# A change to a kernel

A Trainium2 kernel in raw Bass. Each change is traced through the code before it is run; then its result is given, and at the end why.

## The inputs

From the reference program:

~~~python
D_MODEL = 2048
BATCH = 1
SEQ = 256
DEPTH = 1
MEM_LEN = 256
A_HEAD_DIM = 128
A_HEADS = D_MODEL // 256
A_KV_HEADS = A_HEADS // 4
A_GROUP = A_HEADS // A_KV_HEADS
WINDOW = 128
BLOCK = 128
N_BUCKETS = 32
MAX_DISTANCE = 128
B_HEADS = D_MODEL // 512
B_KEY_DIM = 64
B_VAL_DIM = 128
GATE_RANK = 16
GATE_TAU = 16.0
GLA_CHUNK = 16
C_WIDTH = D_MODEL // 4
C_BLOCKS = 4
C_BLOCK_DIM = C_WIDTH // C_BLOCKS
CONV_WIDTH = 4
CONV_LEFT = 2
LRU_C = 8.0
X_HEADS = 4
X_HEAD_DIM = D_MODEL // X_HEADS
D_FF = 4 * D_MODEL
EPS = 1e-6
NEG_INF = -1e30
A_Q = A_HEADS * A_HEAD_DIM
A_KV = A_KV_HEADS * A_HEAD_DIM
B_QK = B_HEADS * B_KEY_DIM
B_V = B_HEADS * B_VAL_DIM
SPLIT_SIZES = (A_Q, A_KV, A_KV, B_QK, B_QK, B_V, B_V, GATE_RANK, GATE_RANK, C_WIDTH, C_WIDTH)
D_IN = sum(SPLIT_SIZES)
D_MIX = A_Q + B_V + C_WIDTH
kernel_name = 'hymba_style_parallel_hybrid_encoder'
~~~

The reference program's inputs, by name, type and shape:

~~~text
x: float32 [1, 256, 2048]
mem: float32 [1, 256, 2048]
rel_bias: float32 [32, 8]
w_in: float32 [1, 2048, 4128]
w_out: float32 [1, 2048, 2048]
attn_sink: float32 [1, 8]
gla_w2_f: float32 [1, 16, 256]
gla_b2_f: float32 [1, 256]
gla_w2_b: float32 [1, 16, 256]
gla_b2_b: float32 [1, 256]
gla_norm: float32 [1, 512]
conv_w: float32 [1, 4, 512]
conv_b: float32 [1, 512]
lru_wa: float32 [1, 2, 4, 128, 128]
lru_ba: float32 [1, 2, 512]
lru_wx: float32 [1, 2, 4, 128, 128]
lru_bx: float32 [1, 2, 512]
lru_lambda: float32 [1, 2, 512]
xq: float32 [1, 2048, 2048]
xk: float32 [1, 2048, 2048]
xv: float32 [1, 2048, 2048]
xo: float32 [1, 2048, 2048]
w_up: float32 [1, 2048, 8192]
w_down: float32 [1, 8192, 2048]
norm_mix_pre: float32 [1, 2048]
norm_mix_post: float32 [1, 2048]
norm_mem: float32 [1, 2048]
norm_x_pre: float32 [1, 2048]
norm_x_post: float32 [1, 2048]
norm_ff_pre: float32 [1, 2048]
norm_ff_post: float32 [1, 2048]
~~~

## The kernel

This version passes the check below. Parts that the changes do not touch are left out, as marked.

~~~python
import math
from contextlib import ExitStack
import numpy as np
import concourse.bass as bass
from concourse import mybir
F32 = mybir.dt.float32
F32R = mybir.dt.float32r
U8 = mybir.dt.uint8
ALU = mybir.AluOpType
ACT = mybir.ActivationFunctionType
AX_X = mybir.AxisListType.X
P = 128
SEQ = 256
MEM = 256
D = 2048
D_IN = 4128
D_FF = 8192
TT = SEQ // P
KC = D // P
NB = 512
UPB = KC // 2
RING = 4
SETS = 4
EPS = 1e-6
A_HEADS, A_KV, A_DIM, WINDOW, N_BUCKETS = 8, 2, 128, 128, 32
B_HEADS, B_KEY, B_VAL, RANK, TAU = 4, 64, 128, 16, 16.0
C_BLKS, TAPS, CONV_LEFT, LRU_C = 4, 4, 2, 8.0
X_HEADS, X_DIM = 4, 512
COL_AQ, COL_AK, COL_BQ, COL_BV, COL_BG, COL_Z, COL_CX, COL_CY = 0, 1024, 1536, 2048, 2560, 3072, 3104, 3616
IN_BLOCKS = [COL_CX, COL_CY, COL_AK, COL_AQ, COL_AQ + NB, COL_BQ, COL_BV, COL_BG]
BLK_K, BLK_V, BLK_OUT, BLK_V_LAST, BLK_Q, BLK_XO, BLK_MLP = 8, 12, 15, 19, 20, 24, 28
QUARTERS = 4
U_OUT, U_Q, U_XO, U_MLP = UPB * BLK_OUT, UPB * BLK_Q, UPB * BLK_XO, UPB * BLK_MLP
UPQ = 8 * UPB
HALF = NB // 2
LEAD, PE_LEAD = UPB + 2, UPB
# ... lines 37 to 42 left out
N_ROWS = _at
REL = 2 * SEQ - 1
LEVELS = 8
def block_chunk(u):
    v = u - UPB * BLK_XO
    if 0 <= v < 2 * UPB:
        early = UPB - 2
        if v < 2 * early:
            return BLK_XO + v // early, v % early
        v -= 2 * early
        return BLK_XO + v // 2, early + v % 2
    return u // UPB, u % UPB
def v_block(n):
    return BLK_V + n if n < X_HEADS - 1 else BLK_V_LAST
def block_end(b):
    return UPB * (b + 1) - (2 if isinstance(b, int) and b == BLK_XO else 0)
def constants():
    ident = np.eye(P, dtype=np.float32)
# ... lines 61 to 71 left out
def build_program(nc, t, out):
    ctx = ExitStack()
    with ctx:
        def sb(name, shape, dt=F32):
            return ctx.enter_context(nc.sbuf_tensor(name, shape, dt))
        def sem(name):
            return ctx.enter_context(nc.semaphore(name))
# ... lines 79 to 85 left out
        M = sb("M", [P, 11264])
        Abuf = sb("Abuf", [P, 2048])
        ident = sb("ident", [P, P])
# ... lines 89 to 91 left out
        sm = sb("sm", [P, 64])
# ... lines 93 to 95 left out
        def view(tensor, at, *shape):
            n = math.prod(shape)
            v = tensor[:, at:at + n]
            if len(shape) == 1:
                return v
            names = "abc"[:len(shape)]
            return v.rearrange(f"p ({' '.join(names)}) -> p {' '.join(names)}", **dict(zip(names, shape)))
# ... lines 103 to 105 left out
        KT = view(KTr, 0, KC, MEM)
        mem_in = view(Vr, 0, TT, D)
# ... lines 108 to 113 left out
        qk = view(M, 3072, 4, 512)
# ... lines 115 to 139 left out
        def col(name, i):
            return prm[:, ROWS[name][0] + i:ROWS[name][0] + i + 1]
        gp = ctx.enter_context(nc.psum_tensor("gp", [P, 2, TT, NB], F32))
        tp = ctx.enter_context(nc.psum_tensor("tp", [P, 4, NB], F32))
        tpair = tp[:, :, :].rearrange("p (a b) (c n) -> p a (b c) n", a=2, c=2)
        toep = nc.dram_tensor("toep", [P * A_HEADS * REL], F32, kind="Internal").ap()
        raw_landed = [sem(f"raw_landed{i}") for i in range(RING)]
        hi_ready, lo_ready, unit_done = sem("hi_ready"), sem("lo_ready"), sem("unit_done")
        blk_evac = sem("blk_evac")
        sq_read = sem("sq_read")
        x_landed = [sem(f"x_landed{j}") for j in range(UPB)]
        mem_landed, ident_landed, rows_landed, wz_landed = (sem(n) for n in ("mem_landed", "ident_landed", "rows_landed", "wz_landed"))
        row0_landed = sem("row0_landed")
        rel_landed, masks_landed, sink_landed, w2_landed = (sem(n) for n in ("rel_landed", "masks_landed", "sink_landed", "w2_landed"))
        gatew_landed, toep_written, bias_landed = sem("gatew_landed"), sem("toep_written"), sem("bias_landed")
        x_again, gain_landed, out_stored = sem("x_again"), sem("gain_landed"), sem("out_stored")
        tab_set = sem("tab_set")
        tok1_gained = sem("tok1_gained")
        y_added, rp_final, y_scaled, y_sum = (sem(n) for n in ("y_added", "rp_final", "y_scaled", "y_sum"))
        pe_warm, z_raw, z_T = sem("pe_warm"), sem("z_raw"), sem("z_T")
        prm_T, prm_ready, rel_mm, rel_ready = sem("prm_T"), sem("prm_ready"), sem("rel_mm"), sem("rel_ready")
        xT, xT_hi, xT_lo = sem("xT"), sem("xT_hi"), sem("xT_lo")
        mT, mT_hi, mT_lo = sem("mT"), sem("mT_hi"), sem("mT_lo")
        wz_hi, wz_lo, z_mm, z_ready, zT_mm, zT_ready = (sem(n) for n in ("wz_hi", "wz_lo", "z_mm", "z_ready", "zT_mm", "zT_ready"))
        ssq_done, var_done, sd_done, rs_done = sem("ssq_done"), sem("var_done"), sem("sd_done"), sem("rs_done")
        blk_T, blk_copied = sem("blk_T"), sem("blk_copied")
        blk_half = sem("blk_half")
        lam_u, lam_e, lam_done = sem("lam_u"), sem("lam_e"), sem("lam_done")
        c_conv, c_gate, c_sig, c_tanh, c_a = (sem(n) for n in ("c_conv", "c_gate", "c_sig", "c_tanh", "c_a"))
        c_frac, c_root, c_scan, cy_gelu, oc_ready, oc_hi, oc_lo = (sem(n) for n in ("c_frac", "c_root", "c_scan", "cy_gelu", "oc_ready", "oc_hi", "oc_lo"))
        a_scores, a_max, a_exp, a_prob, a_T, a_PT, a_pv, a_out = (sem(n) for n in ("a_scores", "a_max", "a_exp", "a_prob", "a_T", "a_PT", "a_pv", "a_out"))
        a_PT2, oa_hi, oa_lo = sem("a_PT2"), sem("oa_hi"), sem("oa_lo")
        la_mm, la_t, la_ln, la_ready, sums0 = sem("la_mm"), sem("la_t"), sem("la_ln"), sem("la_ready"), sem("sums0")
        b_decay, b_prod, b_mm, b_AT = (sem(n) for n in ("b_decay", "b_prod", "b_mm", "b_AT"))
        b_sums, b_cross = sem("b_sums"), sem("b_cross")
        b_o, b_sq, b_var, b_sd, b_norm, b_silu, b_T, ob_hi, ob_lo = (sem(n) for n in ("b_o", "b_sq", "b_var", "b_sd", "b_norm", "b_silu", "b_T", "ob_hi", "ob_lo"))
        n_var, n_sd, n_x, n_T, n_hi, n_lo, n_ssq, n_var2, n_sd2 = (sem(n) for n in ("n_var", "n_sd", "n_x", "n_T", "n_hi", "n_lo", "n_ssq", "n_var2", "n_sd2"))
        q_T, q_copied, q_copied2, x_scores, x_max, x_exp, x_prob, x_T, x_PT, x_pv, x_hi, x_lo = (sem(n) for n in (
            "q_T", "q_copied", "q_copied2", "x_scores", "x_max", "x_exp", "x_prob", "x_T", "x_PT", "x_pv", "x_hi", "x_lo"))
        y_zero, h_sq, h_T, h_hi, h_lo, y_sq, y_out = (sem(n) for n in ("y_zero", "h_sq", "h_T", "h_hi", "h_lo", "y_sq", "y_out"))
        dve_step = sem("dve_step")
        DVE_TILES, POOL_TILES = ((0, 0), (1, 0), (2, 0), (3, 0), (3, 1)), ((0, 1), (1, 1), (2, 1))
        out_d = out.rearrange("(t p) d -> p t d", p=P)
        def store(engine, j, tok):
            engine.dma_start(out_d[:, tok, NB * j:NB * (j + 1)], Y[:, tok, NB * j:NB * (j + 1)]).then_inc(out_stored, 16)
        def half_bank(h):
            return tpair[:, h // 2 % 2, 2 * (h % 2):2 * (h % 2) + 2, :]
        block = ctx.enter_context(nc.Block())
        @block.sync
        def _(sp):
            def load_unit(w, row, column, u):
                sp.dma_start(raw[:, u % RING], w[bass.ds(row, 2 * P), bass.ds(column, NB)]
                             .rearrange("(k p) n -> p k n", p=P)).then_inc(raw_landed[u % RING], 16)
            def load_block(w, b, row, column):
                for c in range(UPB):
                    if not (isinstance(b, int) and UPB * b + c < RING):
                        sp.wait_ge(lo_ready, UPB * b + c - RING + 1)
                    load_unit(w, row + 2 * P * c, column, c)
            w_in = t["w_in"]
            x_d = t["x"].rearrange("(t p) d -> p t d", p=P)
            def load_x(h):
                sp.dma_start(x_in[:, :, HALF * h:HALF * (h + 1)], x_d[:, :, HALF * h:HALF * (h + 1)]).then_inc(x_landed[h], 16)
            for u, halves in enumerate(((0,), (1,), (2, 3), (4, 5))):
                for h in halves:
                    load_x(h)
                load_unit(w_in, 2 * P * u, IN_BLOCKS[0], u)
            for h in (6, 7):
                load_x(h)
            for c in range(RING, UPB):
                sp.wait_ge(lo_ready, c - RING + 1)
                load_unit(w_in, 2 * P * c, IN_BLOCKS[0], c)
            sp.dma_start(mem_in, t["mem"].rearrange("(t p) d -> p t d", p=P)).then_inc(mem_landed, 16)
            for b in range(1, 8):
                load_block(w_in, b, 0, IN_BLOCKS[b])
            for b0, w, blocks in ((BLK_K, t["xk"], 4), (BLK_V, t["xv"], 3), (BLK_OUT, t["w_out"], 4)):
                with sp.Fori(0, blocks) as n:
                    load_block(w, b0 + n, 0, n * NB)
            load_block(t["xv"], BLK_V_LAST, 0, 3 * NB)
            with sp.Fori(0, D // NB) as n:
                load_block(t["xq"], BLK_Q + n, 0, n * NB)
            for u in range(U_XO, U_XO + 2 * UPB):
                b, c = block_chunk(u)
                sp.wait_ge(lo_ready, u - RING + 1)
                load_unit(t["xo"], 2 * P * c, (b - BLK_XO) * NB, u)
            with sp.Fori(2, D // NB) as n:
# ... lines 225 to 230 left out
            for i, (j, tok) in enumerate(DVE_TILES):
                sp.wait_ge(y_out, i + 1)
                store(sp, j, tok)
            sp.wait_ge(out_stored, (len(DVE_TILES) + len(POOL_TILES)) * 16)
        @block.gpsimd
        def _(pool):
            pool.dma_start(rows[0:KC, :], t["norm_mix_pre"].rearrange("(r c) -> r c", c=P)).then_inc(row0_landed, 16)
            for name, (at, n) in list(ROWS.items())[1:]:
                pool.dma_start(Abuf[at:at + n, 0:P], t[name].rearrange("(r c) -> r c", c=P)).then_inc(rows_landed, 16)
            pool.dma_start(wz_raw, t["w_in"][:, COL_Z:COL_Z + 32].rearrange("(k p) n -> p k n", p=P)).then_inc(wz_landed, 16)
            pool.dma_start(onehot, t["onehot"]).then_inc(rel_landed, 16)
            pool.memset(rel_tab[:, :], -1e30).then_inc(tab_set, 1)
# ... lines 243 to 255 left out
            pool.wait_ge(c_gate, 4)
            pool.wait_ge(toep_written, 16)
            pool.dma_start(bias, bass.AP(toep.tensor, SEQ - 1 - P, [[A_HEADS * REL - 1, P], [REL, A_HEADS], [1, SEQ + P]])) \
                .then_inc(bias_landed, 16)
            pool.wait_ge(oc_ready, 1)
            pool.memset(sums[:, 1:3], 0.0).then_inc(sums0, 1)
            pool.wait_ge(ob_lo, 4)
            pool.wait_ge(oa_lo, 2)
            pool.dma_start(X, t["x"].rearrange("(t p) d -> p t d", p=P)).then_inc(x_again, 16)
            pool.dma_start(gain, t["norm_mix_post"].partition_broadcast(P)).then_inc(gain_landed, 16)
            pool.wait_ge(blk_evac, BLK_OUT + 4)
            pool.dma_start(gain, t["norm_x_post"].partition_broadcast(P)).then_inc(gain_landed, 16)
            pool.wait_ge(blk_evac, BLK_XO + 4)
# ... lines 269 to 276 left out
        def _(pe):
# ... lines 278 to 294 left out
            def transpose_block(src, pair, done, chunks=4):
                for i in range(chunks):
                    for tok in range(TT):
                        mm = pe.transpose(tpair[:, pair, i, tok * P:(tok + 1) * P], src[:, tok, i * P:(i + 1) * P], ident[:, :])
                mm.then_inc(done, 1)
            def transpose_half(src, h, tok, done):
                for i in range(2):
                    at = HALF * h + i * P
                    mm = pe.transpose(half_bank(h)[:, i, tok * P:(tok + 1) * P], src[:, tok, at:at + P], ident[:, :])
                if done is not None:
                    mm.then_inc(done, 1)
            def x_half(h):
                pe.wait_ge(x_landed[h], 16)
                if h >= 4:
                    pe.wait_ge(xT_lo, 2 * (h - 3))
                for tok in range(TT):
                    transpose_half(x_in, h, tok, xT if tok == TT - 1 else None)
            pe.wait_ge(ident_landed, 16)
            x_half(0)
            pe.wait_ge(row0_landed, 16)
            pe.transpose(tp[:, 3, 0:KC], rows[0:KC, :], ident[0:KC, 0:KC]).then_inc(prm_T, 1)
            x_half(1)
            def z_product():
                pe.wait_ge(wz_lo, 1)
                pe.wait_ge(prm_ready, 2)
                o = tp[0:2 * RANK, 0, 0:SEQ]
                for kc in range(KC):
                    wh, wl = (w[:, :, :].rearrange("p a b -> p (a b)")[:, kc * 32:(kc + 1) * 32] for w in (XBh, XBl))
                    pe.matmul(o, wh, XAh[:, kc, :], start=(kc == 0), stop=False)
                    pe.matmul(o, wh, XAl[:, kc, :], start=False, stop=False)
                    mm = pe.matmul(o, wl, XAh[:, kc, :], start=False, stop=(kc == KC - 1))
                mm.then_inc(z_mm, 1)
            def gates(i, s, kind):
                if i == 0:
                    pe.wait_ge(gatew_landed, 32)
                    pe.wait_ge(c_conv, 1)
                    pe.wait_ge(mT_lo, KC)
                else:
                    pe.wait_ge(c_sig, i)
                for g in range(C_BLKS):
                    mm = pe.matmul(tpair[:, 1, g, :], gate_w[:, kind, s * C_BLKS + g, :], xc[:, g, :], start=True, stop=True)
                mm.then_inc(c_gate, 1)
            def attn_scores(i):
                g, blk = i // 2, i % 2
                if i == 0:
                    pe.wait_ge(c_sig, 4)
                else:
                    pe.wait_ge(a_out, i)
                pe.wait_ge(blk_copied, 4 + g)
                for h in range(4):
                    mm = pe.matmul(tpair[:, 1, h, :], qT[:, 4 * g + h, blk * P:(blk + 1) * P], kT[:, g, :], start=True, stop=True)
                mm.then_inc(a_scores, 1)
            def attn_transpose(i):
                pe.wait_ge(a_prob, i + 1)
                for kt in range(2):
                    for h in range(4):
                        mm = pe.transpose(tp[:, 2 + kt, h * P:(h + 1) * P], Sb[:, h, kt * P:(kt + 1) * P], ident[:, :])
                mm.then_inc(a_T, 1)
            def attn_pv(i):
                g = i // 2
                pe.wait_ge(a_PT, i + 1)
                pe.wait_ge(a_PT2, i + 1)
                for kt in range(2):
                    mm = pe.matmul(tp[:, 2, :], av[:, kt, g * P:(g + 1) * P], PTb[:, kt, :], start=(kt == 0), stop=(kt == 1))
                mm.then_inc(a_pv, 1)
            def gla_level(lv):
                if lv is None:
                    pe.wait_ge(blk_copied, 6)
                else:
                    pe.wait_ge(b_prod, lv + 1)
                    pe.wait_ge(b_AT, lv + 1)
                for a in range(2):
                    for pair in range(2):
                        at = pair * SEQ
                        def part(hh, arr, tile):
                            return qk[B_KEY * hh:B_KEY * (hh + 1), arr, at + tile * P:at + (tile + 1) * P]
                        for d in range(2 if lv is not None and lv < LEVELS - 1 else 1):
                            for hh in range(2):
                                o = tp[:, hh, (2 * a + pair) * P:(2 * a + pair + 1) * P]
                                rs = slice(B_KEY * hh, B_KEY * (hh + 1))
                                if lv is None:
                                    mm = pe.matmul(o, bqk[rs, 2 + pair, a * P:(a + 1) * P], bqk[rs, pair, a * P:(a + 1) * P],
                                                   start=True, stop=True)
                                elif lv < LEVELS - 1:
                                    oq, q = (v.rearrange("p (m h s) -> p m h s", h=2, s=1 << lv)[:, :, 1 - d, :] for v in (o, part(hh, d, a)))
                                    mm = pe.matmul(oq, part(hh, 2 + d, a), q, start=True, stop=True)
                                else:
                                    mm = pe.matmul(o, part(hh, 2 + a, a), part(hh, a, 1 - a), start=True, stop=True)
                mm.then_inc(b_mm, 1)
            def gla_out():
                pe.wait_ge(b_AT, LEVELS)
                pe.wait_ge(b_cross, 1)
                pe.wait_ge(blk_evac, 7)
                for it in range(TT):
                    for h in range(B_HEADS):
                        pair, hh = h // 2, h % 2
                        o = tp[:, it, h * B_VAL:(h + 1) * B_VAL]
                        pe.matmul(o, ATd[:, hh, 2 * it + pair, :], bv[:, it, h * B_VAL:(h + 1) * B_VAL], start=True, stop=False)
                        mm = pe.matmul(o, ATx[:, hh, 2 * (1 - it) + pair, :], bv[:, 1 - it, h * B_VAL:(h + 1) * B_VAL],
                                       start=False, stop=True)
                mm.then_inc(b_o, 1)
            def cross_scores(n):
                pe.wait_ge(q_copied, n + 1)
                pe.wait_ge(q_copied2, n + 1)
                if n > 0:
                    pe.wait_ge(x_lo, 2 * n)
                for tok in range(TT):
                    for f in range(4):
                        mm = pe.matmul(tp[:, 2, tok * MEM:(tok + 1) * MEM], qx[:, f, tok * P:(tok + 1) * P], KT[:, 4 * n + f, :],
                                       start=(f == 0), stop=(f == 3))
                mm.then_inc(x_scores, 1)
            def cross_transpose(n):
                pe.wait_ge(x_prob, 2 * (n + 1))
                for mt in range(2):
                    for tok in range(TT):
                        mm = pe.transpose(tp[:, 3, mt * SEQ + tok * P:mt * SEQ + (tok + 1) * P], Px[:, tok, mt * P:(mt + 1) * P], ident[:, :])
                mm.then_inc(x_T, 1)
            def cross_pv(n):
                pe.wait_ge(x_PT, n + 1)
                for f in range(4):
                    for mt in range(2):
                        mm = pe.matmul(tpair[:, 1, f, :], Vt[:, mt, n * X_DIM + f * P:n * X_DIM + (f + 1) * P], PTx[:, mt, :],
                                       start=(mt == 0), stop=(mt == 1))
                mm.then_inc(x_pv, 1)
            def next_half(k, h):
                if h >= 4:
                    pe.wait_ge(n_lo, KC * k + 2 * (h - 3))
                for tok in range(TT):
                    pe.wait_ge(n_x, 16 * k + 2 * h + tok + 1)
                    transpose_half(X, h, tok, n_T if tok == TT - 1 else None)
            for u in range(U_MLP):
# ... lines 426 to 444 left out
                if u == 6:
                    pe.wait_ge(rows_landed, 16 * (len(ROWS) - 1))
                    pe.transpose(tp[:, 0, 0:N_ROWS], rows, ident[0:N_ROWS, 0:N_ROWS]).then_inc(prm_T, 1)
                if u == 7:
                    z_product()
                if u == 8:
                    pe.wait_ge(rel_landed, 32)
                    pe.matmul(tp[0:A_HEADS, 2, 0:REL], rel_tab[:, :], onehot, start=True, stop=True).then_inc(rel_mm, 1)
                if u in (9, 13, 17, 21):
                    j = (u - 9) // 4
                    pe.wait_ge(mem_landed, 16)
                    if j == 0:
                        pe.wait_ge(rel_ready, 1)
                    else:
                        pe.wait_ge(mT_lo, 4 * j)
                    transpose_block(mem_in[:, :, NB * j:NB * (j + 1)], 1, mT)
                if u % 8 == 1 and 1 <= u // 8 <= 6:
                    j = u // 8 - 1
                    pe.wait_ge(blk_evac, j + 1)
                    if j == 0:
                        pe.wait_ge(z_raw, 1)
                    if j == 1:
                        pe.wait_ge(zT_ready, 1)
# ... lines 468 to 472 left out
                if u == 12:
                    pe.wait_ge(blk_copied, 1)
                    for tok in range(TT):
                        mm = pe.transpose(tp[:, tok, 0:2 * RANK], zf[:, tok * P:(tok + 1) * P], ident[0:2 * RANK, 0:2 * RANK])
                    mm.then_inc(z_T, 1)
                if u == 14:
                    pe.wait_ge(z_ready, 2)
# ... lines 480 to 527 left out
                    if u == u0 + 10:
                        cross_scores(n)
                    if u == u0 + 13:
                        cross_transpose(n)
                    if u == u0 + 16:
                        cross_pv(n)
            for i in range(16):
                mm = pe.transpose(tp[:, 3, 0:P], ident[:, :], ident[:, :])
            mm.then_inc(pe_warm, 1)
            next_half(1, 0)
            next_half(1, 1)
            def quarter(q, first, last):
                for c0 in range(first, last):
                    n, c = c0 // UPB, c0 % UPB
                    if n in (0, 8):
                        pe.wait_ge(n_lo, KC + 2 * c + 2)
                    if n == 4 and c % 2 == 0:
                        pe.wait_ge(h_lo, 4 * q + c // 2 + 1)
                    Xh, Xl = (XBh, XBl) if 4 <= n < 8 else (XAh, XAl)
                    unit(BLK_MLP + 8 * q + n, U_MLP + UPQ * q + c0, c, n % 2, Xh, Xl)
                    if c == 1 and 1 <= n <= 4:
                        m = n - 1
                        pe.wait_ge(h_sq, 4 * q + m + 1)
                        if m >= 2:
                            pe.wait_ge(h_lo, 4 * q + m - 1)
                        transpose_block(stage[:, m % 2], m % 2, h_T)
# ... lines 554 to 562 left out
        def _(act):
            def hi(u, slot, landed):
                act.wait_ge(raw_landed[slot % RING], landed)
                if not (isinstance(u, int) and u < SETS):
                    act.wait_ge(unit_done, u - SETS + 1)
                nc.scalar.copy(whi[:, slot % SETS], raw[:, slot % RING]).then_inc(hi_ready, 1)
            def chunk_hi(pair, Xh, kc0, gname, done):
                for i in range(4):
                    g = col(gname, kc0 + i)
                    nc.scalar.activation(Xh[:, kc0 + i, :], tpair[:, pair, i, :], ACT.Copy, scale=g).then_inc(done, 1)
            def half_hi(h, gname, done):
                for i in range(2):
                    g = col(gname, 2 * h + i)
                    nc.scalar.activation(XAh[:, 2 * h + i, :], half_bank(h)[:, i, :], ACT.Copy, scale=g).then_inc(done, 1)
            def x_hi_half(h):
                act.wait_ge(xT, h + 1)
                half_hi(h, "norm_mix_pre", xT_hi)
            def next_hi(k, gname, h):
                act.wait_ge(n_T, 8 * k + h + 1)
                half_hi(h, gname, n_hi)
            def post_root(k):
                act.wait_ge(n_var, k + 1)
                nc.scalar.activation(sp_, vp, ACT.Sqrt).then_inc(n_sd, 1)
            def next_square(k, tok):
                act.wait_ge(n_x, 16 * (k + 1))
                if tok == 0:
                    act.wait_ge(sq_read, 8 * (k + 1))
                if k + tok > 0:
                    act.wait_ge(n_ssq, 2 * k + tok)
                nc.scalar.activation(stage[:, :, :, :].rearrange("p a b n -> p (a b n)"), X[:, tok, :], ACT.Square,
                                     accum_out=ssn[:, tok:tok + 1]).then_inc(n_ssq, 1)
            def next_root(k):
                act.wait_ge(n_var2, k + 1)
                nc.scalar.activation(vn, vn, ACT.Sqrt).then_inc(n_sd2, 1)
            def block_square(b, n, k):
                act.wait_ge(unit_done, block_end(b))
                for tok in range(TT):
                    if k + n + tok > 0:
                        act.wait_ge(sq_read, 8 * k + 2 * n + tok)
                    if tok == 1:
                        act.wait_ge(tok1_gained, 4 * k + n + 1)
                    nc.scalar.activation(stage[:, 0, tok, :], gp[:, b % 2, tok, :], ACT.Square, accum_out=ssp[:, tok, n:n + 1]) \
                        .then_inc(sq_read, 1)
            act.dma_start(ident[:, :], t["ident"]).then_inc(ident_landed, 16)
            act.wait_ge(ident_landed, 16)
            nc.scalar.copy(sm[:, 60:61], ident[:, 0:1])
            act.wait_ge(prm_ready, 1)
            for u in range(U_MLP):
                if 4 <= u < 10:
                    x_hi_half(u - 2)
                hi(u, u, 16 * (u // RING + 1))
                if u < 2:
                    x_hi_half(u)
                if u == 5:
                    act.wait_ge(wz_landed, 16)
                    nc.scalar.copy(XBh[:, 0:2, :], wz_raw.rearrange("p a b -> p (a b)")).then_inc(wz_hi, 1)
                if u in (6, 7, 20, 21):
                    i = (6, 7, 20, 21).index(u)
                    if i == 0:
                        for h in range(UPB):
                            act.wait_ge(x_landed[h], 16)
                    if i == 2:
                        act.wait_ge(mem_landed, 16)
                    if i > 0:
                        act.wait_ge(ssq_done, i)
                    src = (x_in if i < 2 else mem_in)[:, i % 2, :]
                    work = stage[:, :, :, :].rearrange("p a b n -> p (a b n)") if i < 2 else view(M, 2048, 2048)
                    nc.scalar.activation(work, src, ACT.Square, accum_out=ssq0[:, i:i + 1]).then_inc(ssq_done, 1)
                for i, at in enumerate((9, 24)):
# ... lines 632 to 673 left out
                for i in range(4):
# ... lines 675 to 680 left out
                    if u == 50 + 11 * i:
                        act.wait_ge(a_T, i + 1)
                        if i == 0:
                            act.wait_ge(oc_ready, 1)
                        nc.scalar.copy(PTb[:, 0, :], tp[:, 2, :]).then_inc(a_PT, 1)
                    if u == 53 + 11 * i:
                        g, blk = i // 2, i % 2
# ... lines 688 to 695 left out
                if u == 57:
                    act.wait_ge(b_mm, 1)
                    nc.scalar.copy(ATd.rearrange("p h a n -> p (h a n)"), tp[:, 0:2, :].rearrange("p h n -> p (h n)")).then_inc(b_AT, 1)
                for lv in range(LEVELS):
                    if u == 56 + 4 * lv:
                        s = 1 << lv
                        if lv == 0:
                            act.wait_ge(la_ready, 2)
                            act.wait_ge(sums0, 1)
                        else:
                            act.wait_ge(b_sums, lv)
                        if lv > 0:
                            act.wait_ge(b_prod, lv)
                        for half, arr in ((1, 0), (0, 2)):
                            src = sums[:, arr:arr + 2, :].rearrange("p a (m h s) -> p (a m) h s", h=2, s=s)[:, :, half, :]
                            dst = decay[:, 1 - half, :].rearrange("p (m s) -> p m s", s=s)
                            nc.scalar.activation(dst, src, ACT.Exp, scale=1.0 / TAU).then_inc(b_decay, 1)
                if u == 68:
                    act.wait_ge(blk_evac, 8)
                    nc.scalar.activation(bg, bg, ACT.Silu).then_inc(b_silu, 1)
                if u == 89:
                    act.wait_ge(b_mm, 1 + LEVELS)
                    nc.scalar.copy(ATx.rearrange("p h a n -> p (h a n)"), tp[:, 0:2, :].rearrange("p h n -> p (h n)")).then_inc(b_cross, 1)
                if u == 92:
                    act.wait_ge(b_o, 1)
# ... lines 721 to 729 left out
                if u == 70:
                    act.wait_ge(oc_ready, 1)
                    nc.scalar.copy(XAh[:, 12:16, :], hf).then_inc(oc_hi, 1)
                if u in (87, 88):
                    g = u - 87
                    act.wait_ge(a_out, 4)
                    nc.scalar.copy(XAh[:, 4 * g:4 * g + 4, :], qT[:, 4 * g:4 * g + 4, :]).then_inc(oa_hi, 1)
                for j in range(6):
                    if u == 8 * j + 14:
                        act.wait_ge(blk_T, j + 1)
                        dst = (cx, cy, kT, qT[:, 0:4], qT[:, 4:8], bqk)[j]
                        nc.scalar.copy(dst[:, 0:2, :], tpair[:, 0, 0:2, :]).then_inc(blk_half, 1)
                for j, at in enumerate((88, 91, 94, 102)):
                    if u == at:
                        act.wait_ge(blk_T, 7 + j)
                        nc.scalar.copy(KT[:, 4 * j:4 * j + 2, :], tpair[:, 1, 0:2, :]).then_inc(blk_half, 1)
                for n in range(4):
                    if u == U_OUT + UPB * n + 11:
# ... lines 748 to 758 left out
                for n in reversed(range(X_HEADS)):
                    u0 = U_Q + UPB * n
                    if u == u0 + 13:
                        act.wait_ge(q_T, n + 1)
                        nc.scalar.copy(qx[:, 0:2, :], tpair[:, 0, 0:2, :]).then_inc(q_copied, 1)
                    if u == u0 + 15:
                        act.wait_ge(x_max, n + 1)
# ... lines 766 to 768 left out
                    if u == u0 + 20:
                        act.wait_ge(x_pv, n + 1)
                        for a in range(2):
                            nc.scalar.copy(XBh[:, 4 * n + 2 * a:4 * n + 2 * a + 2, :], tpair[:, 1, 2 * a:2 * a + 2, :]).then_inc(x_hi, 1)
                if u == U_MLP - UPB:
                    act.wait_ge(sd_done, 1)
                    act.wait_ge(x_exp, 2 * X_HEADS)
                    nc.scalar.activation(sm[:, 61:62], sd0[:, 0:1], ACT.Sqrt)
            def hi_lead(c):
                hi(U_MLP + c, c, 16 * ((U_MLP + c) // RING + 1))
# ... lines 779 to 791 left out
            def quarter(q, last):
                for c in range(LEAD, UPQ if last else UPQ + LEAD):
                    hi(U_MLP + UPQ * q + c, c, 16 * (U_MLP // RING + UPQ // RING * q + c // RING + 1))
                    for n in range(4):
                        if c == UPB * n + 11:
                            act.wait_ge(blk_evac, BLK_MLP + 8 * q + n + 1)
                            nc.scalar.activation(stage[:, n % 2], stage[:, n % 2], ACT.Square).then_inc(h_sq, 1)
                        if c == UPB * n + 14:
                            act.wait_ge(h_T, 4 * q + n + 1)
                            nc.scalar.copy(XBh[:, 4 * n:4 * n + 4, :], tpair[:, n % 2]).then_inc(h_hi, 1)
                        if last and n < 3 and c == 4 * UPB + UPB * n + 11:
                            final_square(n)
            def final_square(n):
                if n < 3:
                    act.wait_ge(blk_evac, BLK_MLP + 8 * 3 + 4 + n + 1)
                for tok in range(TT):
                    if n == 3:
                        act.wait_ge(y_added, tok + 1)
                    if n + tok > 0:
                        act.wait_ge(y_sq, 2 * n + tok)
                    nc.scalar.activation(stage[:, 0, tok, :], Y[:, tok, NB * n:NB * (n + 1)], ACT.Square,
                                         accum_out=ssp[:, tok, n:n + 1]).then_inc(y_sq, 1)
# ... lines 814 to 827 left out
        def _(dve):
            steps = [0]
            def own(ins):
                steps[0] += 1
                ins.then_inc(dve_step, 1)
                dve.wait_ge(dve_step, steps[0])
            def lo(u, slot):
                dve.wait_ge(hi_ready, u + 1)
                nc.vector.tensor_tensor(wlo[:, slot % SETS], raw[:, slot % RING], whi[:, slot % SETS].bitcast(F32), ALU.subtract) \
                    .then_inc(lo_ready, 1)
            def chunk_lo(pair, Xh, Xl, kc0, gname, hi_sem, hi_base, done):
                for i in range(4):
                    if i % 2 == 0:
                        dve.wait_ge(hi_sem, hi_base + i + 2)
                    nc.vector.scalar_tensor_tensor(out=Xl[:, kc0 + i, :], in0=tpair[:, pair, i, :], scalar=col(gname, kc0 + i),
                                                   in1=Xh[:, kc0 + i, :].bitcast(F32), op0=ALU.mult, op1=ALU.subtract).then_inc(done, 1)
            def evac(b, dst, scale, lo_col=0, hi_col=NB, done=True):
                dve.wait_ge(unit_done, block_end(b))
                for tok in range(TT):
                    ins = nc.vector.tensor_scalar(dst[:, tok, :], gp[:, b % 2, tok, lo_col:hi_col], scale[:, tok:tok + 1], None, ALU.mult)
                if done:
                    ins.then_inc(blk_evac, 1)
            def gain_block(b, n, k):
                dve.wait_ge(gain_landed, 16 * (k + 1))
                dve.wait_ge(unit_done, block_end(b))
                if k == 1 and n == 0:
                    dve.wait_ge(n_x, 16)
                for tok in (1, 0):
                    if tok == 0:
                        dve.wait_ge(sq_read, 8 * k + 2 * n + 1)
                    ins = nc.vector.tensor_tensor(Y[:, tok, NB * n:NB * (n + 1)], gp[:, b % 2, tok, :], gain[:, NB * n:NB * (n + 1)], ALU.mult)
                    if tok == 1:
                        ins.then_inc(tok1_gained, 1)
                ins.then_inc(blk_evac, 1)
            def post_norm(k):
                own(nc.vector.reduce_sum(vp, ssp, AX_X))
                nc.vector.tensor_scalar(vp, vp, 1.0 / D, EPS, ALU.mult, ALU.add).then_inc(n_var, 1)
                dve.wait_ge(n_sd, k + 1)
                own(nc.vector.reciprocal(rp, sp_))
            def residual(h):
                c0, c1 = HALF * h, HALF * (h + 1)
                for tok in range(TT):
                    nc.vector.scalar_tensor_tensor(out=X[:, tok, c0:c1], in0=Y[:, tok, c0:c1], scalar=rp[:, tok:tok + 1],
                                                   in1=X[:, tok, c0:c1], op0=ALU.mult, op1=ALU.add).then_inc(n_x, 1)
            def next_residual(k):
                if k == 0:
                    dve.wait_ge(x_again, 16)
                dve.wait_ge(blk_evac, (BLK_OUT if k == 0 else BLK_XO) + 4)
                dve.wait_ge(sq_read, 8 * (k + 1))
                post_norm(k)
                residual(0)
            def half_lo(h, gname, hi_sem, hi_base, done):
                dve.wait_ge(hi_sem, hi_base + 2 * h + 2)
                for i in range(2):
                    kc = 2 * h + i
                    nc.vector.scalar_tensor_tensor(out=XAl[:, kc, :], in0=half_bank(h)[:, i, :], scalar=col(gname, kc),
                                                   in1=XAh[:, kc, :].bitcast(F32), op0=ALU.mult, op1=ALU.subtract).then_inc(done, 1)
            def x_lo_half(h):
                half_lo(h, "norm_mix_pre", xT_hi, 0, xT_lo)
            def next_lo(k, gname, h):
                half_lo(h, gname, n_hi, KC * k, n_lo)
            def next_var(k):
                dve.wait_ge(n_ssq, 2 * (k + 1))
                nc.vector.tensor_scalar(vn, ssn, 1.0 / D, EPS, ALU.mult, ALU.add).then_inc(n_var2, 1)
            def next_rsqrt(k):
                dve.wait_ge(n_sd2, k + 1)
                own(nc.vector.reciprocal(rn, vn))
                if k == 0:
                    own(nc.vector.tensor_scalar(rq, rn, X_DIM ** -0.5, None, ALU.mult))
            dve.wait_ge(prm_T, 1)
            nc.vector.tensor_copy(prm[:, 0:KC], tp[:, 3, 0:KC]).then_inc(prm_ready, 1)
            for u in range(U_MLP):
                if 4 <= u < 10:
# ... lines 901 to 908 left out
                if u == 8:
                    dve.wait_ge(prm_T, 2)
                    nc.vector.tensor_copy(prm[:, KC:N_ROWS], tp[:, 0, KC:N_ROWS]).then_inc(prm_ready, 1)
                    dve.wait_ge(prm_ready, 2)
                if u == 12:
                    dve.wait_ge(masks_landed, 16)
# ... lines 915 to 928 left out
                if u == 12:
                    dve.wait_ge(z_mm, 1)
                    nc.vector.tensor_copy(zf, tp[0:2 * RANK, 0, 0:SEQ]).then_inc(z_raw, 1)
                if u == 17:
                    dve.wait_ge(z_T, 1)
                    for tok in range(TT):
                        nc.vector.tensor_scalar(zs[:, tok, :], tp[:, tok, 0:32], rs0[:, tok:tok + 1], None, ALU.mult).then_inc(z_ready, 1)
# ... lines 936 to 959 left out
                for j in range(8):
# ... lines 961 to 971 left out
                    if j < 6 and u == 8 * j + 14:
                        dve.wait_ge(blk_half, j + 1)
                        if j == 2:
                            nc.vector.memset(sm[:, 60:61], 0.0).then_inc(blk_copied, 1)
                        else:
                            dst = (cx, cy, None, qT[:, 0:4], qT[:, 4:8], bqk)[j]
# ... lines 978 to 1055 left out
                if u == 53:
                    dve.wait_ge(la_ln, 2)
                    for s, arr in ((0, 0), (1, 3)):
                        nc.vector.scalar_tensor_tensor(out=sums[:, arr, :].rearrange("p (a n) -> p a n", a=2), in0=zt[:, 2 * s:2 * s + 2, :],
                                                       scalar=0.0, in1=ze[:, 2 * s:2 * s + 2, :], op0=ALU.min, op1=ALU.subtract) \
                            .then_inc(la_ready, 1)
                for lv in range(LEVELS):
                    s = 1 << lv
                    def half_of(v, half, s=s):
                        return v.rearrange("p (m h s) -> p m h s", h=2, s=s)[:, :, half, :]
                    if u == 57 + 4 * lv:
                        if lv == 0:
                            dve.wait_ge(la_ready, 2)
                        else:
                            dve.wait_ge(b_mm, 1 + lv)
                        dve.wait_ge(b_decay, 2 * (lv + 1))
                        bq, bk = (bqk[:, a:a + 2, :].rearrange("p a n -> p (a n)") for a in (0, 2))
                        for arr, src, half, d in ((0, bq, 1, 0), (3, bk, 1, 1), (2, bk, 0, 0), (1, bq, 0, 1)):
                            dec = decay[:, 1 - half, 256 * d:256 * (d + 1)].rearrange("p (m s) -> p m s", s=s)
                            ins = nc.vector.tensor_tensor(half_of(qk[:, arr, :], half), half_of(src, half), dec, ALU.mult)
                        ins.then_inc(b_prod, 1)
                        if lv < LEVELS - 1:
                            up_f, up_b, low_f, low_b = (half_of(sums[:, i, :], h) for i, h in ((0, 1), (1, 1), (2, 0), (3, 0)))
# ... lines 1079 to 1082 left out
                            nc.vector.tensor_tensor(low_b, low_b, half_of(sums[:, 3, :], 1)[:, :, 0:1].to_broadcast([P, m, s]), ALU.add) \
                                .then_inc(b_sums, 1)
                            dve.wait_ge(b_sums, lv + 1)
                    if lv < LEVELS - 1 and u == 61 + 4 * lv:
                        dve.wait_ge(b_mm, 2 + lv)
# ... lines 1088 to 1192 left out
            def quarter(q, last):
                for c in range(LEAD, UPQ if last else UPQ + LEAD):
                    lo(U_MLP + UPQ * q + c, c)
                    b = BLK_MLP + 8 * q
                    for n in range(4):
                        if c == UPB * n + 11:
                            dve.wait_ge(unit_done, UPB * (b + n + 1))
                            for tok in range(TT):
                                ins = nc.vector.tensor_scalar(stage[:, n % 2, tok, :], gp[:, n % 2, tok, :], rn[:, tok:tok + 1], 0.0, ALU.mult, ALU.max)
                            ins.then_inc(blk_evac, 1)
                        if c == UPB * n + 14:
                            dve.wait_ge(h_hi, 4 * q + n + 1)
                            nc.vector.tensor_tensor(XBl[:, 4 * n:4 * n + 4, :], tpair[:, n % 2], XBh[:, 4 * n:4 * n + 4, :].bitcast(F32),
                                                    ALU.subtract).then_inc(h_lo, 1)
                            dve.wait_ge(h_lo, 4 * q + n + 1)
                        if c == 4 * UPB + UPB * n + 11:
                            add_down(b + 4 + n, n)
                        if last and c == 4 * UPB + UPB * n + 13:
                            final_gain(n)
            def add_down(b, n):
                dve.wait_ge(unit_done, UPB * (b + 1))
                for tok in range(TT):
                    ins = nc.vector.tensor_tensor(Y[:, tok, NB * n:NB * (n + 1)], gp[:, n % 2, tok, :], Y[:, tok, NB * n:NB * (n + 1)], ALU.add)
                ins.then_inc(blk_evac, 1)
                dve.wait_ge(blk_evac, b + 1)
            def final_gain(n):
                dve.wait_ge(gain_landed, 48)
                for tok in range(TT):
                    dst = Y[:, tok, NB * n:NB * (n + 1)] if n < 3 else stage[:, 1, tok, :]
                    if n < 3:
                        dve.wait_ge(y_sq, 2 * n + tok + 1)
                    ins = nc.vector.tensor_tensor(dst, Y[:, tok, NB * n:NB * (n + 1)], gain[:, NB * n:NB * (n + 1)], ALU.mult)
                own(ins)
# ... lines 1226 to 1247 left out
_INS = ["x", "mem", "rel_bias", "w_in", "w_out", "attn_sink", "gla_w2_f", "gla_b2_f", "gla_w2_b", "gla_b2_b", "gla_norm", "conv_w",
        "conv_b", "lru_wa", "lru_ba", "lru_wx", "lru_bx", "lru_lambda", "xq", "xk", "xv", "xo", "w_up", "w_down", "norm_mix_pre",
        "norm_mix_post", "norm_mem", "norm_x_pre", "norm_x_post", "norm_ff_pre", "norm_ff_post"]
def kernel(**inputs):
# ... lines 1252 to 1257 left out
    for name, a in arrays.items():
        ap = nc.dram_tensor(name, a.shape, mybir.dt.from_np(a.dtype), kind="ExternalInput").ap()
# ... lines 1260 to 1265 left out
    out = nc.dram_tensor("out", (1, SEQ, D), F32, kind="ExternalOutput").ap()
# ... lines 1267 to 1270 left out
~~~

## The check

Each version is built for the chip and then run in the instruction-level simulator with its race detector on. The run must end, and the outputs must be finite and agree with the reference within bounds. A version can fail by a data race, a semaphore race, a deadlock, NaN or inf, wrong values, a read of memory that it has not written, or a refusal by the build. The simulator fills memory that was never written with NaN and refuses most reads of bytes that still belong to an earlier tile.

## Change 1, to the kernel above

~~~diff
--- before.py
+++ after.py
@@ -148,7 +148,8 @@
         blk_evac = sem("blk_evac")
         sq_read = sem("sq_read")
         x_landed = [sem(f"x_landed{j}") for j in range(UPB)]
-        mem_landed, ident_landed, rows_landed, wz_landed = (sem(n) for n in ("mem_landed", "ident_landed", "rows_landed", "wz_landed"))
+        mem_landed = [sem(f"mem_landed{j}") for j in range(4)]
+        ident_landed, rows_landed, wz_landed = (sem(n) for n in ("ident_landed", "rows_landed", "wz_landed"))
         row0_landed = sem("row0_landed")
         rel_landed, masks_landed, sink_landed, w2_landed = (sem(n) for n in ("rel_landed", "masks_landed", "sink_landed", "w2_landed"))
         gatew_landed, toep_written, bias_landed = sem("gatew_landed"), sem("toep_written"), sem("bias_landed")
@@ -156,7 +157,7 @@
         tab_set = sem("tab_set")
         tok1_gained = sem("tok1_gained")
         y_added, rp_final, y_scaled, y_sum = (sem(n) for n in ("y_added", "rp_final", "y_scaled", "y_sum"))
-        pe_warm, z_raw, z_T = sem("pe_warm"), sem("z_raw"), sem("z_T")
+        z_raw, z_T = sem("z_raw"), sem("z_T")
         prm_T, prm_ready, rel_mm, rel_ready = sem("prm_T"), sem("prm_ready"), sem("rel_mm"), sem("rel_ready")
         xT, xT_hi, xT_lo = sem("xT"), sem("xT_hi"), sem("xT_lo")
         mT, mT_hi, mT_lo = sem("mT"), sem("mT_hi"), sem("mT_lo")
@@ -170,7 +171,7 @@
         a_scores, a_max, a_exp, a_prob, a_T, a_PT, a_pv, a_out = (sem(n) for n in ("a_scores", "a_max", "a_exp", "a_prob", "a_T", "a_PT", "a_pv", "a_out"))
         a_PT2, oa_hi, oa_lo = sem("a_PT2"), sem("oa_hi"), sem("oa_lo")
         la_mm, la_t, la_ln, la_ready, sums0 = sem("la_mm"), sem("la_t"), sem("la_ln"), sem("la_ready"), sem("sums0")
-        b_decay, b_prod, b_mm, b_AT = (sem(n) for n in ("b_decay", "b_prod", "b_mm", "b_AT"))
+        b_decay, b_prod, b_zero, b_mm, b_AT = (sem(n) for n in ("b_decay", "b_prod", "b_zero", "b_mm", "b_AT"))
         b_sums, b_cross = sem("b_sums"), sem("b_cross")
         b_o, b_sq, b_var, b_sd, b_norm, b_silu, b_T, ob_hi, ob_lo = (sem(n) for n in ("b_o", "b_sq", "b_var", "b_sd", "b_norm", "b_silu", "b_T", "ob_hi", "ob_lo"))
         n_var, n_sd, n_x, n_T, n_hi, n_lo, n_ssq, n_var2, n_sd2 = (sem(n) for n in ("n_var", "n_sd", "n_x", "n_T", "n_hi", "n_lo", "n_ssq", "n_var2", "n_sd2"))
@@ -196,7 +197,7 @@
                         sp.wait_ge(lo_ready, UPB * b + c - RING + 1)
                     load_unit(w, row + 2 * P * c, column, c)
             w_in = t["w_in"]
-            x_d = t["x"].rearrange("(t p) d -> p t d", p=P)
+            x_d, mem_d = (t[name].rearrange("(t p) d -> p t d", p=P) for name in ("x", "mem"))
             def load_x(h):
                 sp.dma_start(x_in[:, :, HALF * h:HALF * (h + 1)], x_d[:, :, HALF * h:HALF * (h + 1)]).then_inc(x_landed[h], 16)
             for u, halves in enumerate(((0,), (1,), (2, 3), (4, 5))):
@@ -208,7 +209,8 @@
             for c in range(RING, UPB):
                 sp.wait_ge(lo_ready, c - RING + 1)
                 load_unit(w_in, 2 * P * c, IN_BLOCKS[0], c)
-            sp.dma_start(mem_in, t["mem"].rearrange("(t p) d -> p t d", p=P)).then_inc(mem_landed, 16)
+                j = c - RING
+                sp.dma_start(mem_in[:, :, NB * j:NB * (j + 1)], mem_d[:, :, NB * j:NB * (j + 1)]).then_inc(mem_landed[j], 16)
             for b in range(1, 8):
                 load_block(w_in, b, 0, IN_BLOCKS[b])
             for b0, w, blocks in ((BLK_K, t["xk"], 4), (BLK_V, t["xv"], 3), (BLK_OUT, t["w_out"], 4)):
@@ -259,6 +261,16 @@
                 .then_inc(bias_landed, 16)
             pool.wait_ge(oc_ready, 1)
             pool.memset(sums[:, 1:3], 0.0).then_inc(sums0, 1)
+            for lv in range(LEVELS - 1):
+                s = 1 << lv
+                if lv == 0:
+                    pool.wait_ge(b_mm, 1)
+                    pool.wait_ge(la_ready, 2)
+                else:
+                    pool.wait_ge(b_mm, 1 + lv)
+                for arr, half in ((2, 1), (3, 0)):
+                    v = qk[:, arr, :].rearrange("p (m h s) -> p m h s", h=2, s=s)[:, :, half, :]
+                    pool.memset(v, 0.0).then_inc(b_zero, 1)
             pool.wait_ge(ob_lo, 4)
             pool.wait_ge(oa_lo, 2)
             pool.dma_start(X, t["x"].rearrange("(t p) d -> p t d", p=P)).then_inc(x_again, 16)
@@ -303,6 +315,9 @@
                     mm = pe.transpose(half_bank(h)[:, i, tok * P:(tok + 1) * P], src[:, tok, at:at + P], ident[:, :])
                 if done is not None:
                     mm.then_inc(done, 1)
+            def keep_warm(n, scratch):
+                for _ in range(n):
+                    pe.transpose(scratch, ident[:, :], ident[:, :])
             def x_half(h):
                 pe.wait_ge(x_landed[h], 16)
                 if h >= 4:
@@ -313,7 +328,9 @@
             x_half(0)
             pe.wait_ge(row0_landed, 16)
             pe.transpose(tp[:, 3, 0:KC], rows[0:KC, :], ident[0:KC, 0:KC]).then_inc(prm_T, 1)
+            keep_warm(8, gp[:, 1, 1, 0:P])
             x_half(1)
+            keep_warm(7, gp[:, 1, 1, 0:P])
             def z_product():
                 pe.wait_ge(wz_lo, 1)
                 pe.wait_ge(prm_ready, 2)
@@ -363,6 +380,8 @@
                 else:
                     pe.wait_ge(b_prod, lv + 1)
                     pe.wait_ge(b_AT, lv + 1)
+                    if lv < LEVELS - 1:
+                        pe.wait_ge(b_zero, 2 * lv + 2)
                 for a in range(2):
                     for pair in range(2):
                         at = pair * SEQ
@@ -376,8 +395,7 @@
                                     mm = pe.matmul(o, bqk[rs, 2 + pair, a * P:(a + 1) * P], bqk[rs, pair, a * P:(a + 1) * P],
                                                    start=True, stop=True)
                                 elif lv < LEVELS - 1:
-                                    oq, q = (v.rearrange("p (m h s) -> p m h s", h=2, s=1 << lv)[:, :, 1 - d, :] for v in (o, part(hh, d, a)))
-                                    mm = pe.matmul(oq, part(hh, 2 + d, a), q, start=True, stop=True)
+                                    mm = pe.matmul(o, part(hh, 2 + d, a), part(hh, d, a), start=(d == 0), stop=(d == 1))
                                 else:
                                     mm = pe.matmul(o, part(hh, 2 + a, a), part(hh, a, 1 - a), start=True, stop=True)
                 mm.then_inc(b_mm, 1)
@@ -452,7 +470,7 @@
                     pe.matmul(tp[0:A_HEADS, 2, 0:REL], rel_tab[:, :], onehot, start=True, stop=True).then_inc(rel_mm, 1)
                 if u in (9, 13, 17, 21):
                     j = (u - 9) // 4
-                    pe.wait_ge(mem_landed, 16)
+                    pe.wait_ge(mem_landed[j], 16)
                     if j == 0:
                         pe.wait_ge(rel_ready, 1)
                     else:
@@ -531,9 +549,7 @@
                         cross_transpose(n)
                     if u == u0 + 16:
                         cross_pv(n)
-            for i in range(16):
-                mm = pe.transpose(tp[:, 3, 0:P], ident[:, :], ident[:, :])
-            mm.then_inc(pe_warm, 1)
+            keep_warm(16, tp[:, 3, 0:P])
             next_half(1, 0)
             next_half(1, 1)
             def quarter(q, first, last):
@@ -575,6 +591,8 @@
                     g = col(gname, 2 * h + i)
                     nc.scalar.activation(XAh[:, 2 * h + i, :], half_bank(h)[:, i, :], ACT.Copy, scale=g).then_inc(done, 1)
             def x_hi_half(h):
+                if h == 0:
+                    act.wait_ge(prm_ready, 1)
                 act.wait_ge(xT, h + 1)
                 half_hi(h, "norm_mix_pre", xT_hi)
             def next_hi(k, gname, h):
@@ -605,8 +623,7 @@
                         .then_inc(sq_read, 1)
             act.dma_start(ident[:, :], t["ident"]).then_inc(ident_landed, 16)
             act.wait_ge(ident_landed, 16)
-            nc.scalar.copy(sm[:, 60:61], ident[:, 0:1])
-            act.wait_ge(prm_ready, 1)
+            nc.scalar.copy(sm[:, 62:63], ident[:, 0:1])
             for u in range(U_MLP):
                 if 4 <= u < 10:
                     x_hi_half(u - 2)
@@ -622,7 +639,8 @@
                         for h in range(UPB):
                             act.wait_ge(x_landed[h], 16)
                     if i == 2:
-                        act.wait_ge(mem_landed, 16)
+                        for j in range(4):
+                            act.wait_ge(mem_landed[j], 16)
                     if i > 0:
                         act.wait_ge(ssq_done, i)
                     src = (x_in if i < 2 else mem_in)[:, i % 2, :]
~~~

### Trace

1. The hunks in order.
- `mem_landed` becomes four semaphores.
- `pe_warm` is removed and `b_zero` is added.
- SP splits the `mem` load into four DMAs of NB columns, issued inside the loop over c = 4..7.
- Pool gains seven rounds of two memsets on `qk` arrays 2 and 3.
- PE gains `keep_warm`: 8 and 7 transposes into `gp[:, 1, 1, 0:P]`, and 16 into `tp[:, 3, 0:P]` late in the run.
- `gla_level` waits for `b_zero` and writes the whole of `o` with two accumulating matmuls, where it used to write strided halves.
- PE waits for `mem_landed[j]`. ACT waits for all four before squaring.
- ACT's `prm_ready` wait moves into `x_hi_half(0)`, and its scratch column moves from `sm` 60 to 62.

2. Semaphore budget. The printed declarations come to about 139 names. Three more for `mem_landed`, one more for `b_zero` and one fewer for `pe_warm` give about 142, under the 256 of the Trainium skill's overview.

3. The `mem` DMAs. For c = 4, 5, 6, 7, `j = c - RING` is 0..3, covering columns 0-511 up to 1536-2047. Each semaphore receives one increment of 16.
PE at u = 9, 13, 17, 21 uses j = 0..3, and `transpose_block(mem_in[:, :, NB * j:NB * (j + 1)], 1, mT)` reads exactly slice j. ACT at u = 20 reads all 2048 columns of token 0 after four waits. At u = 21 it has already passed them.
Can the earlier issue overwrite live bytes of `Vr`? The old DMA waited only for `lo_ready` 4; slice 0 now waits for 1. An alias with `x_in` would already have failed, since `x_in` is read until u = 7. The printed uses show no other early owner, though some views are left out.
Later writes into `Vr` follow the PE transposes, which between them have waited for all four slices. One semaphore per DMA also avoids the mixed counts that the Trainium skill's DMA page warns of.

4. The first `keep_warm`. `gp[:, 1, 1]` is the bank for block 1, token 1. Block 0 uses `gp[:, 0]`, so nothing evacuates that bank before unit 8.
`x_half(0)` and `x_half(1)` write `tp` banks 0 and 1, and the row transpose writes bank 3. No other engine touches the scratch bank then. `ident` has landed by the wait in front of `x_half(0)`, and the output is fp32 like its input.
Block 1's matmuls follow on PE, whose matmuls complete in program order by the Trainium skill's PSUM page. The accumulation flags inside `unit` are left out.

5. The last `keep_warm`. It makes the same 16 writes to `tp` bank 3 as before, minus the `pe_warm` increment. Could a reader of `cross_pv(3)` still be in bank 3? The reads at U_Q + 44 produce `x_hi` and the low half, which feed the XO units issued before this point. Removing an increment does not weaken that order. No printed line waits for `pe_warm`.

6. The ACT changes. At u = 0, `hi(0, ...)` now runs before the `prm_ready` wait; it reads `raw` and writes `whi`, neither of which involves `prm`. The first read of `prm` is in `half_hi(0, ...)`, after `act.wait_ge(prm_ready, 1)`. Halves 1..7 follow on the same engine.
DVE's `prm_ready` increment depends on `prm_T`, which depends on ACT only through the `ident` load that ACT issues before its `prm_ready` wait, so no cycle arises.
Column 62 lies within `[P, 64]`. The printed lines use 60 (DVE memset) and 61 (ACT), neither overlapping it. The map of the other `sm` columns is left out.

7. Is the new GLA product the same where it counts? At level lv, DVE writes q into array 0 half 1 and array 1 half 0, and k into array 2 half 0 and array 3 half 1. Pool zeroes array 2 half 1 and array 3 half 0.
The output at (key, query) is k2·q0 + k3·q1.
- Key half 0, query half 1: valid k2·q0 plus 0 times stale q1.
- Key half 1, query half 0: 0 times stale q0 plus valid k3·q1.
- Same-half entries hold finite garbage. The old form also computed unwanted entries in each output column, because its stationary operand covered all 128 keys, stale half included. The per-level selection in `AT` therefore already had to discard same-half and cross-block entries. The selecting lines are left out.

8. Does 0 times stale become NaN at level 0? Array 0 half 0 and array 1 half 1 have no GLA write yet. `qk` starts at M column 3072, so arrays 0 and 1 are columns 3072-4095. ACT's squares at u = 20 and 21 write `view(M, 2048, 2048)`, columns 2048-4095, which covers both arrays with finite values. Any later tenant overwrites them with computed data. From level 1 the stale halves hold decayed q from the level before. The suspicion closes on the `work` view for the printed writers.

9. PSUM groups. For fixed a and pair, the order is d = 0 (hh 0, hh 1), then d = 1 (hh 0, hh 1). Bank hh sees start at d = 0 and accumulation at d = 1 over the same 128 columns, with no other start in that bank between them.
The next group's start clears bits but not data, by the Trainium skill's PSUM page, and the previous group is finished. Row group 0-63 writes bank 0 and row group 64-127 writes bank 1, so two row tiles never share a bank here.

10. Order of the memsets. Level 0 waits for `b_mm` 1 and `la_ready` 2; level 3 waits for `b_mm` 4; level 6 waits for `b_mm` 7.
At level 3, `b_mm` 4 means the level 2 products are done. PE had waited for `b_prod` 3 and `b_zero` 6 before them, so DVE's earlier writes and Pool's earlier zeros precede both engines' new writes.
Within a level the two engines write opposite halves of arrays 2 and 3, interleaved but disjoint even at s = 1. PE waits for `b_prod` lv + 1 and `b_zero` 2·lv + 2: 2 at level 0, 8 at level 3, 14 at level 6. Pool makes 14 increments. Level 7 waits for no zeros, and reads only array 2 tile 0 with array 0 tile 1, and array 3 tile 1 with array 1 tile 0, all just written.

11. Level 0 against earlier tenants of M 4096-5119. DVE's own first write additionally waits for `b_decay` 2, which Pool does not. ACT's decay step reads `sums` and writes `decay`, not these arrays. Earlier gate-logarithm reads precede `la_ready`, and the recurrent branch precedes `oc_ready`. Attention stays live across these levels, so it cannot share the region that DVE already rewrites. The view map is partly left out.

12. Deadlock. Pool needs `oc_ready`, `b_mm` 1 and `la_ready` 2, none of which depends on `b_zero`. Each later `b_mm` needs only earlier zeros. Pool's next work, the `ob_lo` and `oa_lo` waits, follows the levels in data order anyway. The memsets are plain fp32 SBUF writes, legal for Pool.

13. No fault follows from the printed lines. The riskiest new access is PE's full read of arrays 0 and 1 together with Pool's level 0 zeroing. The M squares and `pe.wait_ge(b_zero, 2 * lv + 2)` close it. Residual risk lies in unseen aliases of M and of `sm` column 62. The forecast is that the version passes.

Verdict before the run: it passes the check (chance of passing: 84 in 100).

### Result

The version passed the check.

## Why change 1 passed

A near version failed with a data race:

~~~text
PsumBankConflict: PSUM bank conflict (core 0): DVE READ(tp) and the earlier PE WRITE(tp) both use PSUM bank 7, partitions 0-31, and nothing orders them: the earlier instruction is PE instruction #13 and engine DVE is only synchronized with PE instructions through #5.
Prior Instruction I-1246 :  PE Matmult out=[dt.float32@tp_set+1536:[[2048, 128], [1, 128]]] in=[dt.float32@ident_set:[[128, 128], [1, 128]], dt.float32@ident_set:[[128, 128], [1, 128]]] start_tensor_calc=True stop_tensor_calc=True is_transpose=True tile_size=(128, 128) tile_position=(0, 0) 
[cut]
~~~

From that version to this one:

~~~diff
--- before.py
+++ after.py
@@ -316,7 +316,7 @@
                 if done is not None:
                     mm.then_inc(done, 1)
-            def keep_warm(n):
+            def keep_warm(n, scratch):
                 for _ in range(n):
-                    pe.transpose(tp[:, 3, 0:P], ident[:, :], ident[:, :])
+                    pe.transpose(scratch, ident[:, :], ident[:, :])
             def x_half(h):
                 pe.wait_ge(x_landed[h], 16)
@@ -329,7 +329,7 @@
             pe.wait_ge(row0_landed, 16)
             pe.transpose(tp[:, 3, 0:KC], rows[0:KC, :], ident[0:KC, 0:KC]).then_inc(prm_T, 1)
-            keep_warm(8)
+            keep_warm(8, gp[:, 1, 1, 0:P])
             x_half(1)
-            keep_warm(7)
+            keep_warm(7, gp[:, 1, 1, 0:P])
             def z_product():
                 pe.wait_ge(wz_lo, 1)
@@ -550,5 +550,5 @@
                     if u == u0 + 16:
                         cross_pv(n)
-            keep_warm(16)
+            keep_warm(16, tp[:, 3, 0:P])
             next_half(1, 0)
             next_half(1, 1)
@@ -624,5 +624,5 @@
             act.dma_start(ident[:, :], t["ident"]).then_inc(ident_landed, 16)
             act.wait_ge(ident_landed, 16)
-            nc.scalar.copy(sm[:, 60:61], ident[:, 0:1])
+            nc.scalar.copy(sm[:, 62:63], ident[:, 0:1])
             for u in range(U_MLP):
                 if 4 <= u < 10:
~~~

The easiest break is the warm-up traffic beside the parameter transpose. PE writes `tp[:, 3, 0:KC]` and increments `prm_T`; DVE then waits for 1 and reads that bank in `nc.vector.tensor_copy(prm[:, 0:KC], tp[:, 3, 0:KC])`. That wait covers PE only through the transpose. `keep_warm(8, gp[:, 1, 1, 0:P])` comes next with no wait, and is safe because its bank lies in `gp`, whose block 1 is evacuated only after `unit_done` 16.

The near version wrote `tp[:, 3, 0:P]` instead. `x_half(0)` makes 4 transposes and the row transpose is the fifth, so "through #5" is that one. Eight warm-ups are #6 to #13, and the message names #13, at `tp_set+1536`, which is 3 × 512, the start of bank 3 of `tp`. The message calls it PSUM bank 7 and names a DVE read of `tp`; the copy into `prm` is likely the reader. The columns also overlap the 16 being read.

The rule comes from the message and from the Trainium skill's PSUM page: two engines on one bank and quadrant need an order. In the original kernel the 16 warm-ups stood only late in the run, after the loop over `U_MLP`. The `b_zero` handshake rests on its own waits. The `sm` column move as a separate cause is not run.

On a chip. No chip run of this version is shown, and a pass in the simulator leaves that open.

The trace in hindsight. The forecast was right. Step 4 decided it: it found the scratch in `gp[:, 1, 1]`, idle before block 1, and noted that the row transpose writes bank 3. It did not name DVE's `prm_ready` copy as the reader kept clear, and step 13 ranked the level 0 zeroing as riskiest instead, so the near fault was closed only indirectly. One sentence of step 8 is false: from level 1 the stale halves do not hold only decayed q from the level before. At level 1 (s = 2) the stale half 0 of array 0 covers positions 4m and 4m + 1, and level 0 wrote only the odd positions, so positions 4m still hold the earlier tenant's values; position 0 of array 0 is never written by these levels. The conclusion that the stale values are finite needs the earlier tenants there too. The counts hold: 139 and then 142 semaphores, 14 zero increments and columns 3072-4095 all recount. Steps 3, 4, 6, 7 and 11 rested partly on left-out lines; step 11's attention argument was an inference. In the simulator, the pass settles the aliases of `Vr`, M and `sm` column 62, and the discarding of same-half entries in `AT`.

To carry over. When filler matmuls are inserted after a PE instruction that signals a PSUM result, check that their scratch bank is not the one another engine is about to read: that signal orders the reader after the producer, not after the fillers.
